# A change to a kernel

A Trainium2 kernel in Tile for eight cores. Each change is traced through the code before it is run; then its result is given, and at the end why.

## The inputs

From the reference program:

~~~python
D_MODEL = 1024
BATCH = 1
SEQ = 128
DEPTH = 2
DEC_BATCH = 1
DEC_SEQ = 1024
PAST_LEN = 128
GRID_W = 64
EXPAND = 2
D_INNER = EXPAND * D_MODEL
N_MIXERS = 2
N_FGROUPS = 8
FG_DIM = D_INNER // N_FGROUPS
N_LRU_HEADS = 8
LRU_HEAD_DIM = D_INNER // N_LRU_HEADS
LRU_C = 8.0
CONV_W = 4
CONV_LEFT = 2
EPS = 1e-6
POS_BASE = 10000.0
kernel_name = "hybrid_fnet_rglru_diffusion_step"
_drawn_inputs = setup_float32
def setup_float32(seed: int = 0) -> dict:
    key = jax.random.key(0)
    ks = iter(jax.random.split(key, 40))
    nrm = lambda shape, s: jax.random.normal(next(ks), shape, jnp.float32) * s
    D, DI = D_MODEL, D_INNER
    def lam_init():
        u = jax.random.uniform(next(ks), (2, DI), jnp.float32, 0.9, 0.999)
        p = u ** (1.0 / LRU_C)
        return jnp.log(p) - jnp.log1p(-p)
    return {
        "x_prompt": nrm((BATCH, SEQ, D), 1.0),
        "x_sample": nrm((DEC_BATCH, DEC_SEQ, D), 1.0),
        "state_lru_1": nrm((DEC_BATCH, 2, DI), 0.5),
        "c": nrm((DEC_BATCH, D), 1.0),
        "c_ctx": nrm((D,), 1.0),
        "norm_g_0": 1.0 + nrm((D,), 0.02),
        "w_ada_0": nrm((D, 3 * D), 0.5 * D ** -0.5),
        "b_ada_0": nrm((3 * D,), 0.02),
        "w_in_0": nrm((D, 2 * DI), D ** -0.5),
        "w_fmix_0": nrm((N_FGROUPS, FG_DIM, FG_DIM), FG_DIM ** -0.5),
        "b_fmix_0": nrm((DI,), 0.02),
        "w_out_0": nrm((DI, D), DI ** -0.5),
        "norm_g_1": 1.0 + nrm((D,), 0.02),
        "w_ada_1": nrm((D, 3 * D), 0.5 * D ** -0.5),
        "b_ada_1": nrm((3 * D,), 0.02),
        "w_in_1": nrm((D, 2 * DI), D ** -0.5),
        "conv_w_1": nrm((CONV_W, DI), CONV_W ** -0.5),
        "conv_b_1": nrm((DI,), 0.02),
        "w_rgate_1": nrm((2, N_LRU_HEADS, LRU_HEAD_DIM, LRU_HEAD_DIM), LRU_HEAD_DIM ** -0.5),
        "b_rgate_1": nrm((2, DI), 0.02),
        "w_igate_1": nrm((2, N_LRU_HEADS, LRU_HEAD_DIM, LRU_HEAD_DIM), LRU_HEAD_DIM ** -0.5),
        "b_igate_1": nrm((2, DI), 0.02),
        "lam_1": lam_init(),
        "w_out_1": nrm((DI, D), DI ** -0.5),
        "final_g": 1.0 + nrm((D,), 0.02),
    }
def setup_float32(seed=0):
    import zlib
    import numpy as np
    out = dict(_drawn_inputs(seed))
    spreads = {}
    factors = {'state_lru_1': 3.401,
     'norm_g_0': 8.0,
     'b_ada_0': 4.91,
     'b_fmix_0': 8.0,
     'norm_g_1': 3.249,
     'b_rgate_1': 8.0,
     'b_igate_1': 7.177,
     'final_g': 2.837}
    for name, (base, spread) in spreads.items():
        noise = np.random.default_rng([zlib.crc32(name.encode()), seed]).standard_normal(out[name].shape)
        drawn = base * np.exp(spread * noise) if base else spread * noise
        out[name] = __import__('jax').numpy.asarray(drawn.astype(out[name].dtype))
    for name, factor in factors.items():
        out[name] = (out[name] * factor).astype(out[name].dtype)
    return out
def setup_inputs():
    return {k: jnp.asarray(v).astype(jnp.bfloat16) for k, v in setup_float32(0).items()}
~~~

## The kernel

This version passes the check below.

~~~python
import numpy as np
import ml_dtypes
from contextlib import ExitStack
import concourse.bass as bass
import concourse.tile as tile
from concourse import mybir
from concourse.kernels.custom_comms.operand import get_peer_info
from concourse.libnrt import ArmIdentity
BF = mybir.dt.bfloat16
F32 = mybir.dt.float32
ACT = mybir.ActivationFunctionType
ALU = mybir.AluOpType
RG = [list(range(8))]
C8 = ("core_a", "core_b", "hbm")
EPS = 1e-6
def input_shard_spec():
    return {
        "x_prompt": (None, C8, None),
        "x_sample": (None, C8, None),
        "state_lru_1": (None, None, C8),
        "w_ada_0": (None, C8),
        "b_ada_0": (C8,),
        "w_ada_1": (None, C8),
        "b_ada_1": (C8,),
        "w_fmix_0": (C8, None, None),
        "b_fmix_0": (C8,),
        "conv_w_1": (None, C8),
        "conv_b_1": (C8,),
        "w_rgate_1": (None, C8, None, None),
        "b_rgate_1": (None, C8),
        "w_igate_1": (None, C8, None, None),
        "b_igate_1": (None, C8),
        "lam_1": (None, C8),
    }
def _tables():
    bf = ml_dtypes.bfloat16
    n, d = 1024, 1024
    q = d // 4
    omega = 1.0 / (10000.0 ** (np.arange(q, dtype=np.float32) / np.float32(q)))
    t = np.arange(n)
    er = (t // 64)[:, None].astype(np.float32) * omega
    ec = (t % 64)[:, None].astype(np.float32) * omega
    pos = np.concatenate([np.sin(er), np.cos(er), np.sin(ec), np.cos(ec)], -1).astype(bf)
    s = np.arange(256)[:, None].astype(np.int64)
    kc = np.concatenate([np.arange(0, 512, 2), np.arange(1, 512, 2), [512]])[None, :]
    ks = np.concatenate([np.arange(0, 512, 2), np.arange(1, 512, 2)])[None, :]
    cs = np.concatenate([np.cos(2 * np.pi * (s * kc % 1024) / 1024), np.sin(2 * np.pi * (s * ks % 1024) / 1024)], 1) / 32.0
    c = np.arange(256)[:, None] * np.arange(256)[None, :] % 256
    chan = np.concatenate([np.cos(2 * np.pi * c / 256), np.sin(2 * np.pi * c / 256)], 1) / 16.0
    p = np.arange(128)[:, None] * np.arange(128)[None, :] % 128
    pr = np.concatenate([np.cos(2 * np.pi * p / 128), -np.sin(2 * np.pi * p / 128)], 1) / np.sqrt(128.0)
    alt = np.ones((1, 256))
    alt[0, 1::2] = -1
    alt /= 32.0
    return dict(
        pos=pos, cs=cs.astype(bf), chan=chan.astype(bf), pr=pr.astype(bf), alt=alt.astype(bf),
        idb=np.eye(128).astype(bf), idf=np.eye(128).astype(np.float32),
        ones=np.ones((128, 128)).astype(bf),
    )
def _arms():
    arms = [ArmIdentity(k, n=512) for k in range(512)]
    return {(a.node_id_4, a.logical): a for a in arms}
def kernel(tc, ins, outs):
    nc = tc.nc
    T = {k: nc.inline_tensor(v, name="tab_" + k) for k, v in _tables().items()}
    dep = mybir.DependencyInfo(mybir.DependencyClass.Sync, mybir.DependencyReason.DATA)
    ET = mybir.EngineType
    with ExitStack() as top:
        sb = top.enter_context(tc.sbuf_pool(name="sb", bufs=1))
        wb = top.enter_context(tc.sbuf_pool(name="wb", bufs=2))
        PP = {}
        pstack = top.enter_context(ExitStack())
        def psum_phase(n, **bufs):
            pstack.close()
            PP.clear()
            for k, b in bufs.items():
                PP[k] = pstack.enter_context(tc.psum_pool(name=f"{k}{n}", bufs=b, reuse_waits="tile"))
        psum_phase(0, bk=8)
        l0 = ExitStack()
        cur = [l0.enter_context(tc.sbuf_pool(name="l0", bufs=1)), l0.enter_context(tc.sbuf_pool(name="w0", bufs=2))]
        def big():
            return PP["big"].tile([128, 1536], F32, name="big")
        def bank(dt=F32):
            return PP["bk"].tile([128, 512 if dt == F32 else 1024], dt, name="bk")
        def banks(n=3):
            return [bank() for _ in range(n)]
        def S(shape, dt, name):
            return sb.tile(shape, dt, name=name)
        def L(shape, dt, name):
            return cur[0].tile(shape, dt, name=name)
        def W(shape, dt, name, **kw):
            return cur[1].tile(shape, dt, name=name, **kw)
        def off(c):
            return 512 * (c // 3) + 144 * (c % 3)
        BANKS = ((0, 3), (3, 3), (6, 2))
        mall = [S([128, 24, 2], F32, f"mall{i}") for i in range(2)]
        HC = ((0, 1), (1, 2), (2, 4), (4, 6), (6, 8))
        hall = [L([128, 8, c1 - c0, 144], BF, f"hall{c0}") for c0, c1 in HC]
        y0a = [L([128, 8, 144], BF, f"y0a{t}") for t in range(2)]
        es = top.enter_context(ExitStack())
        cc = es.enter_context(tc.collective(replica_groups=RG, shared_outs=[x[:] for x in (*mall, *hall, *y0a)], sems=9))
        sems = list(cc.sems)
        top.enter_context(tc.manual_schedule(engines={ET.PE, ET.Activation, ET.DVE, ET.SP, ET.Pool}))
        def xchg(dst, src, gather):
            sem = sems.pop(0)
            if gather:
                kw = dict(repeat="R p f -> S p R f")
            else:
                kw = dict(rearrange="R p S f -> S p R f")
            inc = cc.remote_dma_broadcast_einops(dst, src, remote_sem=sem, **kw)
            cc.wait_inc(sem, inc, acquire=[dst])
            return cc.last_trigger
        def after(d, t):
            tc.add_manual_dep(d.ins, t.ins.name, dep, reason="order")
            return d
        V_ = nc.vector
        A_ = nc.scalar
        mm = nc.tensor.matmul
        ld = nc.sync.dma_start
        def r128(ap):
            return ap.rearrange("(a p) -> a p", p=128)
        def kp(ap):
            return ap.rearrange("(k p) n -> p k n", p=128)
        prA = S([16, 128], BF, "prA")
        prA2 = S([11, 128], BF, "prA2")
        prB = S([13, 128], BF, "prB")
        prC = S([26, 128], BF, "prC")
        idb = S([128, 128], BF, "idb")
        xs = L([128, 1024], BF, "xs")
        xp = L([16, 1024], BF, "xp")
        pos = L([128, 1024], BF, "pos")
        wada = [L([128, 8, 384], BF, f"wada{i}") for i in range(2)]
        for r0, ap in ((0, r128(ins["c"][0, :])), (8, r128(ins["c_ctx"][:]))):
            A_.dma_start(prA[r0:r0 + ap.shape[0], :], ap)
        A_.dma_start(idb[:], T["idb"][:, :])
        A_.dma_start(xp[:], ins["x_prompt"][0, :, :])
        nc.gpsimd.dma_start(prA2[0:3, :], r128(ins["b_ada_0"][:]))
        nc.gpsimd.dma_start(prA2[3:11, :], r128(ins["norm_g_0"][:]))
        ld(xs[:], ins["x_sample"][0, :, :])
        pid = nc.sync.partition_id()
        ld(pos[:], T["pos"][bass.ds(pid * 128, 128), :])
        ld(wada[0][:], kp(ins["w_ada_0"][:, :]))
        w0 = kp(ins["w_in_0"][:, :])
        wu0 = L([128, 8, 256], BF, "wu0")
        wz0 = L([128, 8, 256], BF, "wz0")
        ld(wu0[:], w0[:, :, bass.ds(pid * 256, 256)])
        wfm = L([128, 2, 256], BF, "wfm")
        ld(wfm[:], kp(ins["w_fmix_0"][0, :, :]))
        chan = L([128, 2, 512], BF, "chan")
        ld(chan[:], kp(T["chan"][:, :]))
        def memset(shape, dt, name, v):
            t = S(shape, dt, name)
            nc.gpsimd.memset(t[:], v)
            return t
        epst = memset([128, 1], F32, "epst", EPS)
        ss = S([128, 3], F32, "ss")
        ones = memset([128, 128], BF, "ones", 1.0)
        def preload(name):
            A_.preload_act_table_set(name)
        preload("natural_log_exp_and_others")
        idf = S([128, 128], F32, "idf")
        onesf = memset([128, 128], F32, "onesf", 1.0)
        V_.tensor_copy(idf[:], idb[:])
        def transp_rows(src, n, name):
            ps = bank(BF)
            nc.tensor.transpose(ps[:, 0:n], src[0:n, :], idb[0:n, 0:n])
            o = S([128, n], F32, name)
            V_.tensor_copy(o[:], ps[:, 0:n])
            return o
        junk = L([128, 1024], BF, "junk")
        xpos = L([128, 1024], F32, "xpos")
        pA = transp_rows(prA, 16, "pA")
        cm = S([128, 16], F32, "cm")
        V_.tensor_scalar(cm[:], pA[:], -80.0, None, ALU.max)
        A_.activation(cm[:], cm[:], ACT.Exp, scale=-1.0)
        A_.activation(junk[0:16, :], xp[:], ACT.Square, accum_out=ss[0:16, 2:3])
        hv = (slice(0, 512), slice(512, 1024))
        V_.tensor_tensor(xpos[:, hv[0]], xs[:, hv[0]], pos[:, hv[0]], ALU.add)
        V_.tensor_scalar(cm[:], cm[:], 1.0, None, ALU.add)
        V_.reciprocal(cm[:], cm[:])
        scT = S([128, 16], BF, "scT")
        V_.tensor_tensor(scT[:], cm[:], pA[:], ALU.mult)
        V_.tensor_tensor(xpos[:, hv[1]], xs[:, hv[1]], pos[:, hv[1]], ALU.add)
        for h in range(2):
            A_.activation(junk[:, hv[h]], xpos[:, hv[h]], ACT.Square, accum_out=ss[:, h:h + 1])
        V_.tensor_scalar(ss[:, 0:1], ss[:, 0:1], 1.0 / 1024, EPS, ALU.mult, ALU.add)
        A_.activation(ss[:, 0:1], ss[:, 1:2], ACT.Ln, bias=ss[:, 0:1], scale=1.0 / 1024)
        A_.activation(ss[:, 0:1], ss[:, 0:1], ACT.Exp, scale=-0.5)
        A_.activation(ss[0:16, 2:3], ss[0:16, 2:3], ACT.Ln, bias=epst[0:16, :], scale=1.0 / 1024)
        A_.activation(ss[0:16, 2:3], ss[0:16, 2:3], ACT.Exp, scale=-0.5)
        scv = scT[:].rearrange("p (j k) -> p k j", j=2)
        def ada(i, bias):
            ps = bank()
            for t in range(3):
                for k in range(8):
                    mm(ps[:, 2 * t:2 * t + 2], lhsT=wada[i][:, k, 128 * t:128 * t + 128], rhs=scv[:, k, :],
                       start=k == 0, stop=k == 7)
            mo = S([128, 3, 2], F32, f"mo{i}")
            V_.tensor_tensor(mo[:], ps[:, 0:6].rearrange("p (t j) -> p t j", j=2),
                             bias.unsqueeze(2).broadcast_to([128, 3, 2]), ALU.add)
            xchg(mall[i][:].rearrange("p (r t) j -> p r (t j)", r=8), mo[:].rearrange("p t j -> p (t j)"), True)
        def gscale(i, g):
            gs = S([128, 8, 2], F32, f"gs{i}")
            V_.scalar_tensor_tensor(gs[:], mall[i][:, 8:16, :], 1.0, g.unsqueeze(2).broadcast_to([128, 8, 2]), ALU.add, ALU.mult)
            return gs
        xn = L([128, 1024], BF, "xn")
        xpn = L([16, 1024], BF, "xpn")
        pA2 = transp_rows(prA2, 11, "pA2")
        xT = [S([128, 8, 144], F32, f"xT{i}") for i in range(2)]
        pxT = [bank() for _ in range(2)]
        def res_t(c0, c1):
            for c in range(c0, c1):
                nc.tensor.transpose(pxT[c // 4][:, 128 * (c % 4):128 * (c % 4) + 128], xpos[:, 128 * c:128 * c + 128], idf[:])
        res_t(0, 6)
        ada(0, pA2[:, 0:3])
        res_t(6, 8)
        V_.tensor_scalar(xn[:, hv[0]], xpos[:, hv[0]], ss[:, 0:1], None, ALU.mult)
        V_.tensor_scalar(xpn[:], xp[:], ss[0:16, 2:3], None, ALU.mult)
        V_.tensor_scalar(xn[:, hv[1]], xpos[:, hv[1]], ss[:, 0:1], None, ALU.mult)
        h0 = L([128, 8, 144], BF, "h0")
        ptc = [(bank(BF), 0) for _ in range(2)]
        for _ in range(3):
            b_ = bank(BF)
            ptc += [(b_, 0), (b_, 144)]
        gs0 = gscale(0, pA2[:, 3:11])
        sh0 = mall[0][:, 0:8, :]
        htr = []
        for i, (c0, c1) in enumerate(HC):
            for c in range(c0, c1):
                (ps, o), f0 = ptc[c], 128 * c
                nc.tensor.transpose(ps[:, o + 16:o + 144], xn[:, f0:f0 + 128], idb[:])
                nc.tensor.transpose(ps[:, o:o + 16], xpn[:, f0:f0 + 128], idb[0:16, 0:16])
            for c in range(c0, c1):
                ps, o = ptc[c]
                for j, sl in ((0, slice(16, 144)), (1, slice(0, 16))):
                    src = ps[:, o:o + 144][:, sl]
                    if i in (1, 3):
                        A_.activation(h0[:, c, sl], src, ACT.Identity, bias=sh0[:, c, j:j + 1], scale=gs0[:, c, j:j + 1])
                    else:
                        V_.tensor_scalar(h0[:, c, sl], src, gs0[:, c, j:j + 1], sh0[:, c, j:j + 1], ALU.mult, ALU.add)
            htr.append(xchg(hall[i][:].rearrange("p r k f -> p r (k f)"), h0[:, c0:c1, :].rearrange("p k f -> p (k f)"), True))
        preload("silu_and_others")
        AB = L([128, 2, 512], BF, "AB")
        for it in range(2):
            V_.tensor_copy(xT[0][:, 4 * it:4 * it + 4, 16:144], pxT[it][:].rearrange("p (c s) -> p c s", c=4))
            ps = bank()
            for ab in range(2):
                for k in range(2):
                    mm(ps[:, 256 * ab:256 * ab + 256],
                       lhsT=chan[:, k, 256 * ab + 128 * it:256 * ab + 128 * it + 128], rhs=wfm[:, k, :], start=k == 0, stop=k == 1)
            V_.tensor_copy(AB[:, it, :], ps[:])
        ps = bank(BF)
        for c in range(8):
            nc.tensor.transpose(ps[:, 16 * c:16 * c + 16], xp[:, 128 * c:128 * c + 128], idb[0:16, 0:16])
        V_.tensor_copy(xT[0][:, :, 0:16], ps[:, 0:128].rearrange("p (c s) -> p c s", c=8))
        def dtp(nm):
            return ins[nm][:, :].rearrange("d (t p) -> (d t) p", p=128)
        small = [(prB, 0, r128(ins["b_ada_1"][:])), (prB, 3, r128(ins["b_fmix_0"][:])), (prB, 5, r128(ins["norm_g_1"][:])),
                 (prC, 0, r128(ins["conv_b_1"][:])), (prC, 2, dtp("conv_w_1")),
                 (prC, 10, dtp("b_rgate_1")), (prC, 14, dtp("b_igate_1")), (prC, 18, dtp("lam_1")),
                 (prC, 22, ins["state_lru_1"][0, :, :].rearrange("d (t p) -> (d t) p", p=128))]
        def ld_small(n):
            for _ in range(n):
                dst, r0, ap = small.pop(0)
                ld(dst[r0:r0 + ap.shape[0], :], ap)
        after(ld(wz0[:], w0[:, :, bass.ds(pid * 256 + 2048, 256)]), htr[3])
        cst = L([128, 2, 1025], BF, "cst")
        ld(cst[:], kp(T["cs"][:, :]))
        prt = L([128, 256], BF, "prt")
        ld(prt[:], T["pr"][:, :])
        alt = L([1, 256], BF, "alt")
        ld(alt[:], T["alt"][:, :])
        ld_small(3)
        ld(wada[1][:], kp(ins["w_ada_1"][:, :]))
        ld_small(1)
        wo0 = wb.tile([128, 16, 1024], BF, name="w32")
        wo_src = ins["w_out_0"][:, :].rearrange("(ct p) n -> p ct n", p=128)
        for g in range(4):
            ld(wo0[:, 4 * g:4 * g + 4, :], wo_src[:, 4 * g:4 * g + 4, :])
            if g < 3:
                ld_small(2 if g < 2 else 1)
        w1 = kp(ins["w_in_1"][:, :])
        wu1 = wb.tile([128, 8, 2048], BF, name="w32")
        def mm_h(ps, w, t, k, start, stop):
            q = next(i for i, (c0, c1) in enumerate(HC) if c0 <= k < c1)
            kk = k - HC[q][0]
            for hf in range(2):
                mm(ps[hf][:], lhsT=w[:, k, 128 * t:128 * t + 128], rhs=hall[q][:, 4 * hf:4 * hf + 4, kk, 16:144], start=start, stop=stop)
            mm(ps[2][:, 0:128], lhsT=w[:, k, 128 * t:128 * t + 128], rhs=hall[q][:, :, kk, 0:16], start=start, stop=stop)
        up = [banks(), banks()]
        for c0, c1 in HC:
            for t in range(2):
                for k in range(c0, c1):
                    mm_h(up[t], wu0, t, k, k == 0, k == 7)
        uT = [L([128, 1153], BF, f"uT{t}") for t in range(2)]
        Ue = [L([128, 513], BF, f"Ue{t}") for t in range(2)]
        UF = [L([128, 4, 256], BF, f"UF{t}") for t in range(2)]
        Uo = [L([128, 513], BF, f"Uo{t}") for t in range(2)]
        for t in range(2):
            nc.gpsimd.memset(uT[t][:, 1024:1025], 0.0)
            A_.copy(uT[t][:, 512:1024], up[t][1][:])
            V_.tensor_copy(uT[t][:, 0:512], up[t][0][:])
            A_.copy(uT[t][:, 1025:1153], up[t][2][:, 0:128])
            rev = uT[t][:, 513:1025][:, ::-1]
            V_.tensor_tensor(Ue[t][:, 0:512], uT[t][:, 0:512], rev, ALU.add)
            V_.tensor_tensor(Uo[t][:], uT[t][:, 0:513], uT[t][:, 512:1025][:, ::-1], ALU.subtract)
            nc.gpsimd.tensor_copy(Ue[t][:, 512:513], uT[t][:, 512:513])
            for i, (U, op) in enumerate(((Ue, ALU.add), (Ue, ALU.subtract), (Uo, ALU.subtract), (Uo, ALU.add))):
                V_.tensor_tensor(UF[t][:, i, :], U[t][:, 0:256], U[t][:, 257:513][:, ::-1], op)
        g0 = []
        def zgate(t):
            zp = banks()
            for k in range(8):
                mm_h(zp, wz0, t, k, k == 0, k == 7)
            g = W([128, 1152], BF, name="g0")
            A_.activation(g[:, 1024:1152], zp[2][:, 0:128], ACT.Silu)
            for hf in range(2):
                A_.activation(g[:, 512 * hf:512 * hf + 512], zp[hf][:], ACT.Silu)
            g0.append(g)
        zgate(0)
        V = L([128, 4, 512], BF, "V")
        for m in range(4):
            ps = bank()
            eo, mm_ = divmod(m, 2)
            for par in range(2):
                for t in range(2):
                    mm(ps[:, 256 * par:256 * par + 256], lhsT=UF[t][:, 2 * eo + par, 128 * mm_:128 * mm_ + 128],
                       rhs=AB[:, t, 256 * eo:256 * eo + 256], start=t == 0, stop=t == 1)
            if m == 3:
                A_.copy(V[:, m, :], ps[:])
            else:
                V_.tensor_copy(V[:, m, :], ps[:])
        v5 = L([1, 512], BF, "v5")
        ps = bank()
        for eo, U in ((0, Ue), (1, Uo)):
            for t in range(2):
                mm(ps[0:1, 256 * eo:256 * eo + 256], lhsT=U[t][:, 256:257], rhs=AB[:, t, 256 * eo:256 * eo + 256],
                   start=t == 0, stop=t == 1)
        V_.tensor_copy(v5[:], ps[0:1, :])
        Vp = L([128, 512], BF, "Vp")
        ps = bank()
        for t in range(2):
            mm(ps[:], lhsT=uT[t][:, 1025:1153], rhs=AB[:, t, :], start=t == 0, stop=t == 1)
        A_.copy(Vp[:], ps[:])
        pB = transp_rows(prB, 13, "pB")
        ada(1, pB[:, 0:3])
        y0s = [L([128, 8, 144], BF, f"y0s{t}") for t in range(2)]
        trigs = []
        for t in range(2):
            if t:
                zgate(1)
            g = g0[t]
            bf_ = pB[:, 3 + t:4 + t]
            pp, fq, fp = banks()
            mm(pp[:, 0:128], lhsT=Vp[:, 128 * t:128 * t + 128], rhs=prt[:, 0:128], start=True, stop=False)
            mm(pp[:, 0:128], lhsT=Vp[:, 256 + 128 * t:384 + 128 * t], rhs=prt[:, 128:256], start=False, stop=True)
            ve = v5[0:1, 128 * t:128 * t + 128]
            vo = v5[0:1, 256 + 128 * t:384 + 128 * t]
            def vs(m, par):
                return V[:, m, 256 * par + 128 * t:256 * par + 128 * t + 128]
            for m in range(2):
                mm(pp[:, 128:129], lhsT=vs(m, 0), rhs=cst[:, m, 512:513], start=m == 0, stop=False)
            mm(pp[:, 128:129], lhsT=ve, rhs=alt[0:1, 0:1], start=False, stop=True)
            for par in range(2):
                o = fq[:, 256 * par:256 * par + 256]
                for m in range(2):
                    mm(o, lhsT=vs(2 + m, par), rhs=cst[:, m, 513 + 256 * par:769 + 256 * par], start=m == 0, stop=m == 1 and par == 0)
                if par:
                    mm(o, lhsT=vo, rhs=alt[0:1, :], start=False, stop=True)
            for par in range(2):
                o = fp[:, 256 * par:256 * par + 256]
                for m in range(2):
                    mm(o, lhsT=vs(m, par), rhs=cst[:, m, 256 * par:256 * par + 256], start=m == 0, stop=m == 1 and par == 1)
                if not par:
                    mm(o, lhsT=ve, rhs=alt[0:1, :], start=False, stop=True)
            def nat(ap):
                return ap.rearrange("p (j two) -> p two j", two=2)
            def par_(ap):
                return ap.rearrange("p (two j) -> p two j", two=2)
            Pb = W([128, 512], BF, name="Pb")
            Qs = W([128, 512], BF, name="Qs")
            Y = W([128, 1024], BF, name="Y0")
            V_.scalar_tensor_tensor(y0s[t][:, :, 0:16], pp[:, 0:128].rearrange("p (r s) -> p r s", r=8), bf_,
                                    g[:, 1024:1152].rearrange("p (r s) -> p r s", r=8), ALU.add, ALU.mult)
            V_.tensor_scalar(Y[:, 512:513], pp[:, 128:129], bf_, None, ALU.add)
            V_.tensor_copy(nat(Qs[:]), par_(fq[:]))
            A_.activation(nat(Pb[:]), par_(fp[:]), ACT.Identity, bias=bf_)
            V_.tensor_tensor(Y[:, 0:512], Pb[:, 0:512], Qs[:], ALU.subtract)
            V_.tensor_tensor(Y[:, 513:1024][:, ::-1], Pb[:, 1:512], Qs[:, 1:512], ALU.add)
            V_.tensor_tensor(y0s[t][:, :, 16:144], Y[:].rearrange("p (r s) -> p r s", r=8),
                             g[:, 0:1024].rearrange("p (r s) -> p r s", r=8), ALU.mult)
            trigs.append(xchg(y0a[t][:], y0s[t][:], False))
        for g in range(4):
            d = ld(wu1[:, 2 * g:2 * g + 2, :], w1[:, 2 * g:2 * g + 2, 0:2048])
            if g:
                after(d, trigs[g // 2])
        wr = [[None, None], [None, None]]
        for gi, nm in enumerate(("w_rgate_1", "w_igate_1")):
            for d in range(2):
                w = S([128, 2, 256], BF, f"wg{gi}{d}")
                ld(w[:], kp(ins[nm][d, 0, :, :]))
                wr[gi][d] = w
        pC = transp_rows(prC, 26, "pC")
        def lam_consts():
            lam = pC[:, 18:22]
            e1 = S([128, 4], F32, "e1")
            A_.activation(e1[:], lam, ACT.Abs)
            A_.activation(e1[:], e1[:], ACT.Exp, scale=-1.0)
            A_.activation(e1[:], e1[:], ACT.Ln, bias=1.0)
            sp = S([128, 4], F32, "sp")
            V_.tensor_scalar(sp[:], lam, -1.0, 0.0, ALU.mult, ALU.max)
            V_.tensor_tensor(sp[:], sp[:], e1[:], ALU.add)
            sp4n = S([128, 4], F32, "sp4n")
            sp2 = S([128, 4], F32, "sp2")
            V_.tensor_scalar(sp4n[:], sp[:], -4.0, None, ALU.mult)
            V_.tensor_scalar(sp2[:], sp[:], 2.0, None, ALU.mult)
            bh = S([128, 8], F32, "bh")
            V_.tensor_scalar(bh[:], pC[:, 10:18], 0.5, None, ALU.mult)
            diag = S([128, 8, 128], BF, "diag")
            for i in range(8):
                V_.tensor_scalar(diag[:, i, :], idb[:], pC[:, 2 + i:3 + i], None, ALU.mult)
            return sp4n, sp2, bh, diag
        def out_mm(wo, ya, ps, t, b):
            c0, n = BANKS[b]
            for c in range(c0, c0 + n):
                for r in range(8):
                    mm(ps[b][:, 144 * (c - c0):144 * (c - c0) + 144], lhsT=wo[:, 2 * r + t, 128 * c:128 * c + 128], rhs=ya[:, r, :],
                       start=t == 0 and r == 0 and c == c0, stop=t == 1 and r == 7 and c == c0 + n - 1)
        def out_evac(ps, gate, xin, xout, b):
            c0, n = BANKS[b]
            for c in range(c0, c0 + n):
                o = ps[b][:, 144 * (c - c0):144 * (c - c0) + 144]
                V_.scalar_tensor_tensor(xout[:, c, 16:144], o[:, 16:144], gate[:, c, 0:1], xin[:, c, 16:144], ALU.mult, ALU.add)
                V_.scalar_tensor_tensor(xout[:, c, 0:16], o[:, 0:16], gate[:, c, 1:2], xin[:, c, 0:16], ALU.mult, ALU.add)
        po = banks()
        for b in range(3):
            out_mm(wo0, y0a[0], po, 0, b)
        preload("natural_log_exp_and_others")
        sp4n, sp2, bh, diag = lam_consts()
        gs1 = gscale(1, pB[:, 5:13])
        for b in range(3):
            out_mm(wo0, y0a[1], po, 1, b)
        sh1 = mall[1][:, 0:8, :]
        gate1 = mall[1][:, 16:24, :]
        xg = S([128, 8, 146], BF, "xg")
        sq = L([128, 8, 144], BF, "sq")
        h1 = S([128, 8, 144], BF, "h1")
        R = S([128, 146], F32, "R")
        nc.gpsimd.memset(R[:, 144:146], 1.0)
        V_.tensor_copy(xg[:, :, 144:146], sh1)
        for b, (c0, n) in enumerate(BANKS):
            out_evac(po, mall[0][:, 16:24, :], xT[0], xT[1], b)
            A_.activation(sq[:, c0:c0 + n, :], xT[1][:, c0:c0 + n, :], ACT.Square)
            for j, sl, w in ((0, slice(16, 144), 128), (1, slice(0, 16), 16)):
                V_.tensor_tensor(xg[:, c0:c0 + n, sl], xT[1][:, c0:c0 + n, sl],
                                 gs1[:, c0:c0 + n, j:j + 1].broadcast_to([128, n, w]), ALU.mult)
        es.close()
        l0.close()
        cur[0] = top.enter_context(tc.sbuf_pool(name="l1", bufs=1, reuse_waits="tile"))
        cur[1] = top.enter_context(tc.sbuf_pool(name="w1", bufs=2, reuse_waits="tile"))
        u1a = [L([128, 8, 146], BF, f"u1a{t}") for t in range(2)]
        y1a = [L([128, 8, 144], BF, f"y1a{t}") for t in range(2)]
        sta = S([128, 8, 4], F32, "sta")
        fins = [L([128, 8, 512], BF, f"fins{h}") for h in range(2)]
        finp = L([16, 8, 1024], BF, "finp")
        cc = top.enter_context(tc.collective(replica_groups=RG, shared_outs=[x[:] for x in (*u1a, *y1a, *fins, finp, sta)], sems=8))
        sems = list(cc.sems)
        cats = [L([128, 1158], BF, f"cat{t}") for t in range(2)]
        for t in range(2):
            for c0, c1 in ((0, 2), (1026, 1029), (1157, 1158)):
                nc.gpsimd.memset(cats[t][:, c0:c1], 0.0)
        ubs = [L([128, 2], F32, f"ub{t}") for t in range(2)]
        def cat_part(eng, t, r0, r1, j):
            c0, w, src = (2, 128, u1a[t][:, r0:r1, 16:144]) if j == 0 else (1029, 16, u1a[t][:, r0:r1, 0:16])
            dst = cats[t][:, c0 + w * r0:c0 + w * r1].rearrange("p (r s) -> p r s", r=r1 - r0)
            if eng is A_:
                A_.activation(dst, src, ACT.Identity, bias=ubs[t][:, j:j + 1])
            else:
                V_.tensor_scalar(dst, src, ubs[t][:, j:j + 1], None, ALU.add)
        u1s = [L([128, 8, 146], BF, f"u1s{t}") for t in range(2)]
        g1 = [L([128, 8, 144], BF, f"g1{t}") for t in range(2)]
        trigs = []
        for t in range(2):
            ps = banks()
            def u_mm(r, k):
                b = r // 3
                c0, n = BANKS[b]
                mm(ps[b][:, 146 * (r - c0):146 * (r - c0) + 146], lhsT=wu1[:, k, 256 * r + 128 * t:256 * r + 128 * t + 128],
                   rhs=xg[:, k, :], start=k == 0 and r == c0, stop=k == 7 and r == c0 + n - 1)
            if t == 0:
                pss = bank()
                for k in range(8):
                    for r in range(8):
                        u_mm(r, k)
                    for c in {5: range(6), 7: range(6, 8)}.get(k, ()):
                        mm(pss[:, 0:144], lhsT=ones[:], rhs=sq[:, c, :], start=c == 0, stop=c == 7)
                A_.activation(R[:, 0:144], pss[:, 0:144], ACT.Ln, bias=epst[:], scale=1.0 / 1024)
                A_.activation(R[:, 0:144], R[:, 0:144], ACT.Exp, scale=-0.5)
                preload("exp_and_others")
            else:
                for r in range(8):
                    for k in range(8):
                        u_mm(r, k)
            for b, (c0, n) in enumerate(BANKS):
                if t and b == 2:
                    A_.copy(ubs[0][:], u1a[0][:, 0, 144:146])
                    cat_part(A_, 0, 0, 3, 0)
                    cat_part(V_, 0, 3, 8, 0)
                    cat_part(A_, 0, 0, 8, 1)
                V_.tensor_tensor(u1s[t][:, c0:c0 + n, :], ps[b][:, 0:146 * n].rearrange("p (r s) -> p r s", r=n),
                                 R[:].unsqueeze(1).broadcast_to([128, n, 146]), ALU.mult)
            trigs.append(xchg(u1a[t][:], u1s[t][:], False))
        wz1 = wb.tile([128, 8, 2048], BF, name="w32")
        for g in range(4):
            after(ld(wz1[:, :, 512 * g:512 * g + 512], w1[:, :, 2048 + 512 * g:2560 + 512 * g]), trigs[1])
        gB = S([128, 1024], BF, "gB")
        after(ld(gB[:], ins["final_g"][:].partition_broadcast(128)), trigs[1])
        wo1 = wb.tile([128, 16, 1024], BF, name="w32")
        wo1_src = ins["w_out_1"][:, :].rearrange("(ct p) n -> p ct n", p=128)
        for g in range(4):
            after(ld(wo1[:, 4 * g:4 * g + 4, :], wo1_src[:, 4 * g:4 * g + 4, :]), trigs[1])
        uc = [L([128, 1152], BF, f"uc{t}") for t in range(2)]
        def gate_mm(gi, d, jt):
            ps = big()
            for k in range(2):
                for o0, n in ((0, 512), (512, 512), (1024, 128)):
                    mm(ps[:, o0:o0 + n], lhsT=wr[gi][d][:, k, 128 * jt:128 * jt + 128], rhs=uc[k][:, o0:o0 + n],
                       start=k == 0, stop=k == 1)
            return ps
        V_.tensor_copy(ubs[1][:], u1a[1][:, 0, 144:146])
        for r0, r1, j in ((0, 5, 0), (5, 8, 0), (0, 8, 1)):
            cat_part(V_, 1, r0, r1, j)
        psum_phase(1, bk=5, big=1)
        for t in range(2):
            ps = banks()
            b_ = pC[:, t:t + 1]
            for j, (o0, n, i0) in enumerate(((0, 512, 0), (512, 512, 512), (1024, 128, 1027))):
                for k in range(4):
                    mm(ps[j][:, 0:n], lhsT=diag[:, 2 * k + t, :], rhs=cats[t][:, i0 + k:i0 + k + n], start=k == 0, stop=k == 3)
                if j == 1:
                    V_.tensor_scalar(uc[t][:, o0:o0 + n], ps[j][:, 0:n], b_, None, ALU.add)
                else:
                    A_.activation(uc[t][:, o0:o0 + n], ps[j][:, 0:n], ACT.Identity, bias=b_)
        first = gate_mm(0, 0, 0)
        psum_phase(2, bk=2, big=2)
        xn1 = W([128, 1152], F32, name="a", bufs=4)[:].rearrange("p (c s) -> p c s", c=8)
        nc.gpsimd.tensor_tensor(xn1, xg[:, :, 0:144], R[:, 0:144].unsqueeze(1).broadcast_to([128, 8, 144]), ALU.mult)
        for j, sl, w in ((0, slice(16, 144), 128), (1, slice(0, 16), 16)):
            nc.gpsimd.tensor_tensor(h1[:, :, sl], xn1[:, :, sl], sh1[:, :, j:j + 1].broadcast_to([128, 8, w]), ALU.add)
        def z_mm(t, b, ps, dep_on=None):
            c0, n = BANKS[b]
            for r in range(c0, c0 + n):
                for k in range(8):
                    m = mm(ps[:, 144 * (r - c0):144 * (r - c0) + 144], lhsT=wz1[:, k, (2 * r + t) * 128:(2 * r + t) * 128 + 128],
                           rhs=h1[:, k, :], start=k == 0 and r == c0, stop=k == 7 and r == c0 + n - 1)
                    if dep_on is not None:
                        after(m, dep_on)
                        dep_on = None
        def g1v(t, b):
            c0, n = BANKS[b]
            return g1[t][:, c0:c0 + n, :].rearrange("p r s -> p (r s)")
        st = S([128, 4], F32, "st")
        y1s = [L([128, 8, 144], BF, f"y1s{t}") for t in range(2)]
        un = {}
        yd = {}
        def gates(jt, d):
            x = 2 * d + jt
            rp = gate_mm(0, d, jt) if (jt, d) != (0, 0) else first
            a = W([128, 1152], F32, name="a", bufs=4)
            A_.activation(a[:], rp[:, 0:1152], ACT.Tanh, bias=bh[:, x:x + 1], scale=0.5)
            ip = gate_mm(1, d, jt)
            ti = W([128, 1152], BF, name="ti")
            A_.activation(ti[:], ip[:, 0:1152], ACT.Tanh, bias=bh[:, 4 + x:5 + x], scale=0.5)
            q = W([128, 1152], BF, name="q", bufs=3)
            last = A_.activation(q[:], a[:], ACT.Tanh, bias=sp2[:, x:x + 1], scale=sp2[:, x:x + 1])
            A_.activation(a[:], a[:], ACT.Exp, bias=sp4n[:, x:x + 1], scale=sp4n[:, x:x + 1])
            iu = W([128, 1152], BF, name="iu", bufs=3)
            un[jt, d] = (a, q, iu, ti)
            return last
        def gated_in(jt, d):
            a, q, iu, ti = un[jt, d]
            V_.tensor_scalar(ti[:], ti[:], 1.0, None, ALU.add)
            V_.tensor_tensor(iu[:], ti[:], uc[jt][:], ALU.mult)
            V_.scalar_tensor_tensor(iu[:], a[:], 1.0, iu[:], ALU.add, ALU.mult)
        def root(jt, d):
            q = un[jt, d][1]
            A_.activation(q[:], q[:], ACT.Sqrt, scale=0.25)
        def times(eng, jt, d):
            _, q, iu, _ = un[jt, d]
            eng.tensor_tensor(iu[:], iu[:], q[:], ALU.mult)
        def scan(jt, d):
            x = 2 * d + jt
            a, q, iu, _ = un[jt, d]
            y = W([128, 1152], BF, name=f"y{d}", bufs=2 - d)
            init = pC[:, 22 + x:23 + x]
            def rv(z, s0, e0):
                return z[:, s0:e0][:, ::-1] if d else z[:, s0:e0]
            V_.tensor_tensor_scan(rv(y, 0, 1024), rv(a, 0, 1024), rv(iu, 0, 1024), init, ALU.mult, ALU.add)
            V_.tensor_tensor_scan(rv(y, 1024, 1152), rv(a, 1024, 1152), rv(iu, 1024, 1152), 0.0, ALU.mult, ALU.add)
            e = 1024 if d else 1151
            (A_.copy if jt else nc.gpsimd.tensor_copy)(st[:, x:x + 1], y[:, e:e + 1])
            yd[jt, d] = y
        def y_out(jt):
            for s0, s1, o0, o1 in ((0, 1024, 16, 144), (1024, 1152, 0, 16)):
                (V_ if jt else nc.gpsimd).tensor_tensor(y1s[jt][:, :, o0:o1], yd[jt, 0][:, s0:s1].rearrange("p (r s) -> p r s", r=8),
                                 yd[jt, 1][:, s0:s1].rearrange("p (r s) -> p r s", r=8), ALU.add)
            xchg(y1a[jt][:], y1s[jt][:], False)
        yz = []
        def gated(t):
            o = L([128, 8, 144], BF, f"yz{t}")
            if t:
                V_.tensor_tensor(o[:], y1a[t][:], g1[t][:], ALU.mult)
            else:
                for r0 in (0, 4):
                    nc.gpsimd.tensor_tensor(o[:, r0:r0 + 4, :], y1a[t][:, r0:r0 + 4, :], g1[t][:, r0:r0 + 4, :], ALU.mult)
            yz.append(o)
        xrow = xT[0][:].rearrange("p c s -> p (c s)")[:, 0:1024]
        gateB = S([128, 1024], F32, "gateB")
        dg = W([128, 1152], F32, name="a", bufs=4)[:, 0:1024].rearrange("p (c s) -> p c s", c=8)
        nc.gpsimd.tensor_tensor(dg, idf[:].unsqueeze(1).broadcast_to([128, 8, 128]),
                                gate1[:, :, 0:1].broadcast_to([128, 8, 128]), ALU.mult)
        def rows(dst, f):
            for h in range(2):
                ps = bank()
                for c in range(4):
                    f(ps[:, 128 * c:128 * c + 128], 4 * h + c)
                V_.tensor_copy(dst[:, 512 * h:512 * h + 512], ps[:])
        gates(0, 0)
        rows(xrow, lambda o, c: nc.tensor.transpose(o, xT[1][:, c, 16:144], idf[:]))
        gated_in(0, 0)
        gates(0, 1)
        rows(gateB, lambda o, c: mm(o, lhsT=onesf[:], rhs=dg[:, c, :], start=True, stop=True))
        gated_in(0, 1)
        gates(1, 0)
        for b in range(3):
            ps = bank()
            z_mm(0, b, ps)
            V_.tensor_copy(g1v(0, b), ps[:, 0:144 * BANKS[b][1]])
        gated_in(1, 0)
        for jt, d in ((0, 0), (0, 1), (1, 0)):
            root(jt, d)
        times(V_, 0, 0)
        times(nc.gpsimd, 0, 1)
        times(nc.gpsimd, 1, 0)
        scan(0, 0)
        scan(0, 1)
        y_out(0)
        late = gates(1, 1)
        root(1, 1)
        for r0 in (0, 4):
            A_.activation(g1[0][:, r0:r0 + 4, :], g1[0][:, r0:r0 + 4, :], ACT.Silu)
        for b in range(3):
            ps = bank() if b < 2 else big()
            z_mm(1, b, ps, late if b == 0 else None)
            A_.activation(g1v(1, b), ps[:, 0:144 * BANKS[b][1]], ACT.Silu)
        preload("natural_log_exp_and_others")
        scan(1, 0)
        gated_in(1, 1)
        times(V_, 1, 1)
        gated(0)
        scan(1, 1)
        y_out(1)
        xchg(sta[:], st[:], True)
        psum_phase(3, bk=8)
        pr_ = [bank() for _ in range(5)]
        pc_ = bank()
        RC = ((0, 256), (256, 512), (512, 768), (768, 896), (896, 1024))
        def out_row(t, q, r0=0, r1=8):
            n0, n1 = RC[q]
            for r in range(r0, r1):
                mm(pr_[q][:, 0:n1 - n0], lhsT=yz[t][:, r, 16:144], rhs=wo1[:, 2 * r + t, n0:n1],
                   start=t == 0 and r == 0, stop=t == 1 and r == 7)
        def out_col(t):
            for c in range(8):
                for r in range(8):
                    mm(pc_[:, 16 * c:16 * c + 16], lhsT=wo1[:, 2 * r + t, 128 * c:128 * c + 128], rhs=yz[t][:, r, 0:16],
                       start=t == 0 and r == 0 and c == 0, stop=t == 1 and r == 7 and c == 7)
        for r0 in (0, 4):
            for q in range(5):
                out_row(0, q, r0, r0 + 4)
        gated(1)
        xf = W([128, 1152], F32, name="a", bufs=4)[:, 0:1024]
        xq = W([128, 1152], BF, name="q", bufs=3)[:, 0:1024]
        xw = W([128, 1152], BF, name="iu", bufs=3)[:, 0:1024]
        sq = W([128, 1152], BF, name="ti")[:, 0:1024]
        acc = S([128, 5], F32, "acc")
        rr = S([128, 2], F32, "rr")
        fs = W([128, 1152], BF, name="y0")[:, 0:1024]
        fp_ = W([128, 1152], BF, name="y1", bufs=1)[0:16, 0:1024]
        for q in range(5):
            sl = slice(*RC[q])
            out_row(1, q)
            V_.tensor_tensor(xf[:, sl], pr_[q][:, 0:RC[q][1] - RC[q][0]], gateB[:, sl], ALU.mult)
            V_.tensor_tensor(xq[:, sl], xf[:, sl], xrow[:, sl], ALU.add)
            A_.activation(sq[:, sl], xq[:, sl], ACT.Square, accum_out=acc[:, q:q + 1])
            nc.gpsimd.tensor_tensor(xw[:, sl], xq[:, sl], gB[:, sl], ALU.mult)
        V_.tensor_reduce(rr[:, 1:2], acc[:, 0:4], mybir.AxisListType.X, ALU.add)
        V_.tensor_scalar(rr[:, 1:2], rr[:, 1:2], 1.0 / 1024, EPS, ALU.mult, ALU.add)
        A_.activation(rr[:, 0:1], acc[:, 4:5], ACT.Ln, bias=rr[:, 1:2], scale=1.0 / 1024)
        A_.activation(rr[:, 0:1], rr[:, 0:1], ACT.Exp, scale=-0.5)
        for hh in range(2):
            V_.tensor_scalar(fs[:, 512 * hh:512 * hh + 512], xw[:, 512 * hh:512 * hh + 512], rr[:, 0:1], None, ALU.mult)
        def prompt_out():
            out_col(0)
            out_col(1)
            xp1 = S([128, 2, 8, 16], F32, "xp1")
            xpb = S([128, 2, 8, 16], BF, "xpb")
            V_.tensor_tensor(xp1[:, 0], pc_[:, 0:128].rearrange("p (c s) -> p c s", c=8),
                             gate1[:, :, 1:2].broadcast_to([128, 8, 16]), ALU.mult)
            V_.tensor_tensor(xpb[:, 0], xp1[:, 0], xT[1][:, :, 0:16], ALU.add)
            A_.activation(xpb[:, 1], xpb[:, 0], ACT.Square)
            pn = bank(BF)
            for c in range(8):
                nc.tensor.transpose(pn[0:16, 128 * c:128 * c + 128], xpb[:, 0, c, :], idb[:])
            ps = bank()
            for c in range(8):
                mm(ps[0:16, 0:1], lhsT=xpb[:, 1, c, :], rhs=ones[:, 0:1], start=c == 0, stop=c == 7)
            rp_ = S([16, 1], F32, "rp_")
            A_.activation(rp_[:], ps[0:16, 0:1], ACT.Ln, bias=epst[0:16, :], scale=1.0 / 1024)
            A_.activation(rp_[:], rp_[:], ACT.Exp, scale=-0.5)
            V_.scalar_tensor_tensor(fp_, pn[0:16, :], rp_[:], gB[0:16, :], ALU.mult, ALU.mult)
        by = _arms()
        s0, s1, s2 = sems.pop(0), sems.pop(0), sems.pop(0)
        parts = [(s0, fins[0], fs[:, 0:512]), (s1, fins[1], fs[:, 512:1024]), (s2, finp, fp_)]
        def to_root(group):
            for arm in tc.SwitchCoreId([ET.Pool]):
                base = arm.logical - arm.logical % 8
                rank = arm.logical - base
                root_pa = by[arm.node_id_4, base].pa
                p = get_peer_info(arm.pa, root_pa)
                n = sum(bin(get_peer_info(by[arm.node_id_4, base + r].pa, root_pa).peer_dma_mask).count("1") for r in range(8))
                for sem, dst, src in group:
                    cc.remote_dma(dst[:, rank, :], src, remote_sem=sem, pid=p.peer_pid, routing_id=p.peer_routing_id,
                                  dma_engine_mask=p.peer_dma_mask)
                if rank == 0:
                    for sem, dst, src in group:
                        cc.wait_inc(sem, n, acquire=[dst[:]])
        to_root(parts[0:2])
        with tc.If(pid == 0):
            ys = outs[1][0, :, :].rearrange("(r p) f -> p r f", p=128)
            for hh in range(2):
                ld(ys[:, :, 512 * hh:512 * hh + 512], fins[hh][:])
        prompt_out()
        to_root(parts[2:3])
        stp = S([128, 2, 8, 2], F32, "stp")
        V_.tensor_copy(stp[:], sta[:].rearrange("p r (d t) -> p d r t", d=2))
        ps, = banks(1)
        nc.tensor.transpose(ps[0:32, 0:128], stp[:].rearrange("p d r t -> p (d r t)"), idf[:])
        sto = S([32, 128], BF, "sto")
        V_.tensor_copy(sto[:], ps[0:32, 0:128])
        with tc.If(pid == 0):
            ld(outs[0][0, :, :].rearrange("(r p) f -> p r f", p=16), finp[:])
            ld(outs[2][0, :, :].rearrange("d (a p) -> (d a) p", p=128), sto[:])
~~~

## The check

Each version is built for the chip and then run in the instruction-level simulator with its race detector on. The run must end, and the outputs must be finite and agree with the reference within bounds. A version can fail by a data race, a semaphore race, a deadlock, NaN or inf, wrong values, a read of memory that it has not written, or a refusal by the build. The simulator fills memory that was never written with NaN and refuses most reads of bytes that still belong to an earlier tile. Tile gives a tile its slot at its first write; tiles of one tag take their slots in the order in which the code first writes them, while other ready work may be reordered; a deadlock over slots is found when the kernel is built.

## Change 1, to the kernel above

~~~diff
--- before.py
+++ after.py
@@ -520,8 +520,7 @@
         for g in range(4):
             after(ld(wo1[:, 4 * g:4 * g + 4, :], wo1_src[:, 4 * g:4 * g + 4, :]), trigs[1])
         uc = [L([128, 1152], BF, f"uc{t}") for t in range(2)]
-        def gate_mm(gi, d, jt):
-            ps = big()
+        def gate_mm(gi, d, jt, ps):
             for k in range(2):
                 for o0, n in ((0, 512), (512, 512), (1024, 128)):
                     mm(ps[:, o0:o0 + n], lhsT=wr[gi][d][:, k, 128 * jt:128 * jt + 128], rhs=uc[k][:, o0:o0 + n],
@@ -530,9 +529,10 @@
         V_.tensor_copy(ubs[1][:], u1a[1][:, 0, 144:146])
         for r0, r1, j in ((0, 5, 0), (5, 8, 0), (0, 8, 1)):
             cat_part(V_, 1, r0, r1, j)
-        psum_phase(1, bk=5, big=1)
+        psum_phase(2, bk=2, big=2)
+        bigA, bigB = big(), big()
         for t in range(2):
-            ps = banks()
+            ps = [bank(), bank(), bigA]
             b_ = pC[:, t:t + 1]
             for j, (o0, n, i0) in enumerate(((0, 512, 0), (512, 512, 512), (1024, 128, 1027))):
                 for k in range(4):
@@ -541,8 +541,7 @@
                     V_.tensor_scalar(uc[t][:, o0:o0 + n], ps[j][:, 0:n], b_, None, ALU.add)
                 else:
                     A_.activation(uc[t][:, o0:o0 + n], ps[j][:, 0:n], ACT.Identity, bias=b_)
-        first = gate_mm(0, 0, 0)
-        psum_phase(2, bk=2, big=2)
+        first = gate_mm(0, 0, 0, bigB)
         xn1 = W([128, 1152], F32, name="a", bufs=4)[:].rearrange("p (c s) -> p c s", c=8)
         nc.gpsimd.tensor_tensor(xn1, xg[:, :, 0:144], R[:, 0:144].unsqueeze(1).broadcast_to([128, 8, 144]), ALU.mult)
         for j, sl, w in ((0, slice(16, 144), 128), (1, slice(0, 16), 16)):
@@ -563,24 +562,31 @@
         y1s = [L([128, 8, 144], BF, f"y1s{t}") for t in range(2)]
         un = {}
         yd = {}
-        def gates(jt, d):
+        def gates(jt, d, pr, pi, order):
             x = 2 * d + jt
-            rp = gate_mm(0, d, jt) if (jt, d) != (0, 0) else first
+            rp = gate_mm(0, d, jt, pr) if (jt, d) != (0, 0) else first
+            ip = gate_mm(1, d, jt, pi)
             a = W([128, 1152], F32, name="a", bufs=4)
-            A_.activation(a[:], rp[:, 0:1152], ACT.Tanh, bias=bh[:, x:x + 1], scale=0.5)
-            ip = gate_mm(1, d, jt)
             ti = W([128, 1152], BF, name="ti")
-            A_.activation(ti[:], ip[:, 0:1152], ACT.Tanh, bias=bh[:, 4 + x:5 + x], scale=0.5)
             q = W([128, 1152], BF, name="q", bufs=3)
-            last = A_.activation(q[:], a[:], ACT.Tanh, bias=sp2[:, x:x + 1], scale=sp2[:, x:x + 1])
-            A_.activation(a[:], a[:], ACT.Exp, bias=sp4n[:, x:x + 1], scale=sp4n[:, x:x + 1])
             iu = W([128, 1152], BF, name="iu", bufs=3)
+            A_.activation(rp[:, 0:1152], rp[:, 0:1152], ACT.Tanh, bias=bh[:, x:x + 1], scale=0.5)
+            for i in order:
+                if i == "i":
+                    A_.activation(ti[:], ip[:, 0:1152], ACT.Tanh, bias=bh[:, 4 + x:5 + x], scale=0.5)
+                else:
+                    last = A_.activation(q[:], rp[:, 0:1152], ACT.Tanh, bias=sp2[:, x:x + 1], scale=sp2[:, x:x + 1])
+            A_.activation(a[:], rp[:, 0:1152], ACT.Exp, bias=sp4n[:, x:x + 1], scale=sp4n[:, x:x + 1])
             un[jt, d] = (a, q, iu, ti)
             return last
-        def gated_in(jt, d):
+        def gated_in(jt, d, pool=False):
             a, q, iu, ti = un[jt, d]
-            V_.tensor_scalar(ti[:], ti[:], 1.0, None, ALU.add)
-            V_.tensor_tensor(iu[:], ti[:], uc[jt][:], ALU.mult)
+            if pool:
+                nc.gpsimd.tensor_tensor(iu[:], ti[:], uc[jt][:], ALU.mult)
+                V_.tensor_tensor(iu[:], iu[:], uc[jt][:], ALU.add)
+            else:
+                V_.tensor_scalar(ti[:], ti[:], 1.0, None, ALU.add)
+                V_.tensor_tensor(iu[:], ti[:], uc[jt][:], ALU.mult)
             V_.scalar_tensor_tensor(iu[:], a[:], 1.0, iu[:], ALU.add, ALU.mult)
         def root(jt, d):
             q = un[jt, d][1]
@@ -625,18 +631,19 @@
                 for c in range(4):
                     f(ps[:, 128 * c:128 * c + 128], 4 * h + c)
                 V_.tensor_copy(dst[:, 512 * h:512 * h + 512], ps[:])
-        gates(0, 0)
+        gates(0, 0, None, bigA, "iq")
         rows(xrow, lambda o, c: nc.tensor.transpose(o, xT[1][:, c, 16:144], idf[:]))
         gated_in(0, 0)
-        gates(0, 1)
+        gates(0, 1, bigA, bigB, "qi")
         rows(gateB, lambda o, c: mm(o, lhsT=onesf[:], rhs=dg[:, c, :], start=True, stop=True))
         gated_in(0, 1)
-        gates(1, 0)
+        gates(1, 0, bigB, bigA, "qi")
         for b in range(3):
             ps = bank()
             z_mm(0, b, ps)
+            if b == 2:
+                gated_in(1, 0)
             V_.tensor_copy(g1v(0, b), ps[:, 0:144 * BANKS[b][1]])
-        gated_in(1, 0)
         for jt, d in ((0, 0), (0, 1), (1, 0)):
             root(jt, d)
         times(V_, 0, 0)
@@ -644,18 +651,18 @@
         times(nc.gpsimd, 1, 0)
         scan(0, 0)
         scan(0, 1)
-        y_out(0)
-        late = gates(1, 1)
+        late = gates(1, 1, bigA, bigB, "iq")
         root(1, 1)
         for r0 in (0, 4):
             A_.activation(g1[0][:, r0:r0 + 4, :], g1[0][:, r0:r0 + 4, :], ACT.Silu)
         for b in range(3):
-            ps = bank() if b < 2 else big()
+            ps = bank() if b < 2 else bigA
             z_mm(1, b, ps, late if b == 0 else None)
             A_.activation(g1v(1, b), ps[:, 0:144 * BANKS[b][1]], ACT.Silu)
         preload("natural_log_exp_and_others")
         scan(1, 0)
-        gated_in(1, 1)
+        gated_in(1, 1, True)
+        y_out(0)
         times(V_, 1, 1)
         gated(0)
         scan(1, 1)
~~~

### Trace

1. Hunks in order.
 - `gate_mm` takes `ps` and no longer calls `big()`.
 - `psum_phase(1, bk=5, big=1)` becomes `psum_phase(2, bk=2, big=2)` with `bigA, bigB = big(), big()`. The convolution uses `[bank(), bank(), bigA]`.
 - `first` goes to `bigB`, and the later phase switch is removed.
 - `gates` takes `pr, pi, order`. The first tanh is written back into PSUM, `q` and `a` read `rp`, and tile `a` is first written by the Exp. Tags: a, ti, q, iu.
 - `gated_in` gains a Pool form: `ti*uc`, then `+uc`.
 - Call sites name bigA/bigB explicitly, and `gated_in(1, 0)` moves into the z loop at `b == 2`.
 - `y_out(0)` moves after `scan(1, 0)` and `gated_in(1, 1, True)`. The third bank of `z_mm(1, …)` is `bigA`. Tags: y0, y1; the y1a[0] exchange.

2. PSUM space. A `big` tile is 1536 fp32 = 6144 bytes = 3 banks. `bk=2, big=2` takes 2 + 6 = 8 banks, exactly PSUM. `PP` holds both keys before `big()` is called. Only two `big` tiles are ever made in this phase, bigA first written by the convolution and bigB by `first`, so no third tile waits for a slot. Both are last used before `psum_phase(3, bk=8)`.

3. Convolution by hand. For t=0 the matmuls write bank slots 0 and 1 and `bigA[:, 0:128]`. ACT evacuates j=0, DVE j=1, ACT j=2. For t=1 two new bank tiles wait for those evacuations, and bigA is rewritten after ACT's read, a tracked same-tile dependency. Each group starts with `start=k == 0` in its own bank. No evacuation needs a later PE instruction, so this closes.

4. Does bigA or bigB get overwritten before its last read?
 - `first`: bigB. gates(0,0): `ip` = bigA, after the t=1 convolution read.
 - gates(0,1): `rp` = bigA waits for the ti tanh of (0,0). `ip` = bigB waits for the Exp of (0,0), which reads `rp` = bigB.
 - gates(1,0): `rp` = bigB waits for the ti tanh of (0,1). `ip` = bigA waits for the Exp of (0,1).
 - gates(1,1): `rp` = bigA waits for the ti of (1,0). `ip` = bigB waits for the Exp of (1,0).
 - z_mm(1,2): bigA waits for the Exp of (1,1).
 Each awaited ACT instruction depends only on earlier PE work, and both engines keep code order. Tile makes the waits from the accesses to these same tiles, so neither a race nor a PE–ACT cycle is seen.

5. Is the in-place tanh legal? Its output is `rp[:, 0:1152]` in fp32 PSUM. The Trainium skill's PSUM page allows ScalarE to read PSUM and to write it with 4-byte dtypes. All 1152 columns were written by the three column groups 512+512+128. It crosses three banks, but the one-bank limit there is for a matmul. The same page says ScalarE writes leave the written-bits alone. The next `gate_mm` into the tile has `start=k == 0` in each of the three banks, so the tanh data is never added to.

6. The last z group in bigA: `start=k == 0 and r == c0` with c0=6 clears bank 0's bits, writing columns 0:144. For r=7, columns 144:288 begin without start on clear bits, so the first matmul overwrites and the later ones accumulate. 288 columns fit in one bank. Closed.

7. Values. `q` reads the fp32 tanh from `rp`, as it formerly did from `a`. The Exp reads `rp` after `q` has, without changing `rp`. `order` contains both letters every time, so `last` is bound, and for (1,1) it is the q activation that `z_mm(1, 0)` depends on. `pr=None` at (0,0) is not evaluated since `first` is taken.

8. Pool form: `iu = ti*uc`, then `iu + uc`, then `(a+1)*iu`: algebraically `(ti+1)*uc*(a+1)`. The product is rounded to bf16 before the add. Where ti is near -1 the absolute error is about 2^-9 of uc, the same size as the rounding of `ti` itself to bf16. All Pool operands (ti, uc, iu) are in SBUF, and every partition stays in its own lane. DVE's add on `iu` waits for Pool's write through the tile.

9. Tag `a`, bufs=4. First writes in code order: xn1, dg, a(0,0), a(0,1), a(1,0), a(1,1), xf. a(1,0) takes xn1's slot after Pool has made h1. a(1,1) takes dg's after the gateB matmuls on PE. xf takes a(0,0)'s after scan(0,0). Moving the first write from the tanh to the Exp does not change this order.

10. Tags q, iu, ti.
 - q(1,1) waits for `times(V_, 0, 0)`, which precedes it in code and needs only `root(0, 0)` from ACT, already ahead of gates(1,1).
 - ti(1,0) waits for gated_in(0,0), and ti(1,1) for gated_in(0,1). Both lie earlier on DVE.
 - iu(1,1) is now first written by Pool and waits for scan(0,0).
 DVE's scan(0,0) and scan(0,1) need Pool's `times` for (0,1), which stands before that write on Pool. No cycle.

11. gated_in(1,0) at `b == 2` sits on DVE between the z copies b=1 and b=2. It needs ti and a of (1,0) from ACT. ACT there waits for neither the z copies nor the third bank. z_mm(0,2) waits for the b=0 copy, which is earlier. `times(nc.gpsimd, 1, 0)` follows in code, so its `iu` is written.

12. y1 has `bufs=2 - d` = 1 for d=1, so can scan(1,1) hang on the moved y_out(0)? y(1,1) needs y(0,1) released: its readers are the Pool st copy and Pool's y_out(0). Pool runs the two `times`, the st copies, the ti*uc product, then y_out(0). The product needs ti(1,1) from ACT, which needs gate_mm for (1,1) and gated_in(0,1); none wait for scan(1,1). y_out(0) is written before scan(1,1) in code, so the slot can be freed. y(1,0) takes the second y0 slot and needs nothing released.

13. Exchanges. The order of `sems.pop(0)` stays u1a0, u1a1, y1a0, y1a1, sta, so each semaphore keeps its destination and count. y_out(0) still precedes `gated(0)`, which reads y1a[0] after the wait with `acquire=[dst]`. If that wait sits on Pool, it could delay gated(0) and the Pool work behind it, not any peer's send of y1a[0]: every core's product and y_out(0) stand ahead of the wait. The inside of the collective calls is not printed.

14. ACT tail: root(1,1), Silu on g1[0], z Silus, then the copy in scan(1,0). The copy waits for DVE's scan(1,0), which needs `times` of (1,0). DVE's gated_in(1,1) needs the Exp of (1,1), already past. Later tiles (xq, xw, sq, fs, fp_) come into slots whose last readers precede them.

15. Weighing: no fault found. The riskiest new access is scan(1,1)'s write into the single y1 slot with y_out(0) delayed behind a Pool product. It closes because `y_out(0)` stands before `scan(1, 1)` and the product waits only for ACT work ahead of it and scan(0,0). The in-place PSUM tanh is next, closed by fp32 and the `start` of each following group. The forecast is a pass, with small residual doubt about the unprinted collective calls.

Verdict before the run: it passes the check (chance of passing: 87 in 100).

### Result

The version passed the check.

## Why change 1 passed

A near version deadlocked:

~~~text
concourse.bass_interp.DeadlockException: Deadlock detected!
Core 0, ins I-1074, BassTilePoolBoundary (release boundary of pool big1) from kernel.py::74 deadlocked waiting for instruction I-1107, InstActivation from kernel.py::580 to complete in instruction I-1074
Core 0, ins I-1074, BassTilePoolBoundary (release boundary of pool big1) from kernel.py::74 deadlocked waiting for instruction I-1106, InstActivation from kernel.py::579 to complete in instruction I-1074
Core 0, ins I-1074, BassTilePoolBoundary (release boundary of pool big1) from kernel.py::74 deadlocked waiting for instruction I-3576, BassTileRelease from test.py::544 to start in instruction I-1074
[cut]
~~~

From that version to this one:

~~~diff
--- before.py
+++ after.py
@@ -530,7 +530,8 @@
         for r0, r1, j in ((0, 5, 0), (5, 8, 0), (0, 8, 1)):
             cat_part(V_, 1, r0, r1, j)
-        psum_phase(1, bk=5, big=1)
+        psum_phase(2, bk=2, big=2)
+        bigA, bigB = big(), big()
         for t in range(2):
-            ps = banks()
+            ps = [bank(), bank(), bigA]
             b_ = pC[:, t:t + 1]
             for j, (o0, n, i0) in enumerate(((0, 512, 0), (512, 512, 512), (1024, 128, 1027))):
@@ -541,7 +542,5 @@
                 else:
                     A_.activation(uc[t][:, o0:o0 + n], ps[j][:, 0:n], ACT.Identity, bias=b_)
-        first = gate_mm(0, 0, 0, big())
-        psum_phase(2, bk=2, big=2)
-        bigA, bigB = big(), big()
+        first = gate_mm(0, 0, 0, bigB)
         xn1 = W([128, 1152], F32, name="a", bufs=4)[:].rearrange("p (c s) -> p c s", c=8)
         nc.gpsimd.tensor_tensor(xn1, xg[:, :, 0:144], R[:, 0:144].unsqueeze(1).broadcast_to([128, 8, 144]), ALU.mult)
~~~

The place most likely to break is the tile `first`. In `gates(0, 0, None, bigA, "iq")` it is read by the first tanh, by the `q` activation and by the Exp. On ACT the last two stand behind the `ti` tanh, which needs `ip` in `bigA`. `psum_phase(2, bk=2, big=2)` with `bigA, bigB = big(), big()` before the convolution keeps this right: `first = gate_mm(0, 0, 0, bigB)` sits in the same pool as `bigA`, and no pool closes between them.

The near version took `first` from pool `big1`, closed that pool, and took `bigA` from the next phase. Its message has the boundary I-1074 of `big1` waiting for activations I-1106 and I-1107 at lines 579 and 580, which by the line counts of the diffs are the `q` and Exp reads of `first`. Those wait on ACT for the `ti` tanh, which waits for `gate_mm` into `bigA`, which waits for the boundary. The message names the boundary's side; the other links follow from the code.

The original kernel also crossed a boundary with `first` alive, but its only reader was the tanh into `a`, issued before the `ip` tanh. The deciding rule comes from the message and the code: a pool's boundary waits for every access to its tiles, so none of these may sit in order behind work that needs a next pool on the same bytes. A chip run is not run.

The trace in hindsight. The forecast was right. Step 4 decided it: every reuse of `bigA` and `bigB` waits only for earlier ACT work. Step 2 placed both tiles in one phase, but no step asked what the removed boundary would do to `first` with its two later readers, so the real risk was met indirectly. Step 15 ranked the y1 slot riskiest; the near message shows a pool boundary instead. Two sentences are too strong, though neither changes the forecast. Step 4 says that each awaited ACT instruction depends only on earlier PE work, but some also wait for a tile slot that DVE or Pool frees, as steps 9 and 10 list: the `ti` tanh of (1,0) waits for `gated_in(0, 0)`. Step 10 says that `scan(0, 0)` needs Pool's `times` for (0,1), but it needs only `times(V_, 0, 0)` on DVE; of the two scans only `scan(0, 1)` needs Pool's product. Step 13 rested on a conditional about left-out collective code; the settled fact is that `cc.wait_inc` by default holds no engine, so the only Pool work that waits for the count is `gated(0)` itself, because it reads `y1a[0]`, and nothing ahead of it is held. The pass settles in the simulator the doubts over the in-place PSUM tanh, the single y1 slot and the moved `y_out(0)`.

To carry over. When a change adds later readers to a PSUM tile that crosses a pool switch, check whether any of them stands in order on its engine behind work that needs a next pool on the same bytes. If so, let both tiles share one pool, as here, or put the readers first.
